# Feed-forward phase: storage of the transposed activations and their row-product forms, placement of the deferred gain-and-bias work, and timing of the summed down-weight additions

A Trainium2 kernel in Tile, reviewed for correctness before it was run.

## The reference

~~~python
import math
import jax, jax.numpy as jnp
from jax import lax
import numpy as np
D_MODEL = 1024
BATCH = 1
SEQ = 256
DEPTH = 1
MEM_LEN = 256
POOL_WIDTH = D_MODEL // 2
POOL_WINDOWS = (2, 4, 8, 16)
POOL_GROUP = POOL_WIDTH // len(POOL_WINDOWS)
ATTN_WIDTH = D_MODEL - POOL_WIDTH
ATTN_HEAD_DIM = 64
ATTN_HEADS = ATTN_WIDTH // ATTN_HEAD_DIM
IN_WIDTH = POOL_WIDTH + 3 * ATTN_WIDTH
MOBA_BLOCK = 256
MOBA_TOPK = 3
Q_CHUNK = 16
XATTN_HEADS = 4
XATTN_HEAD_DIM = D_MODEL // XATTN_HEADS
D_FF = -(-8 * D_MODEL // (3 * 256)) * 256
DEEPNORM_ALPHA = (2.0 * DEPTH) ** 0.25
DEEPNORM_BETA = (8.0 * DEPTH) ** -0.25
LN_EPS = 1e-5
kernel_name = "hymba_pool_moba_deepnorm_layer"
def layer_norm(x, g, b):
    xf = x.astype(jnp.float32)
    mu = jnp.mean(xf, axis=-1, keepdims=True)
    var = jnp.mean(jnp.square(xf - mu), axis=-1, keepdims=True)
    return ((xf - mu) * lax.rsqrt(var + LN_EPS) * g + b).astype(x.dtype)
def multiscale_pool(u, w_pool, pool_scale):
    B_, S_, _ = u.shape
    uf = u.astype(jnp.float32)
    cs = jnp.pad(jnp.cumsum(uf, axis=1), ((0, 0), (1, 0), (0, 0)))
    t = jnp.arange(S_)
    groups = []
    for g, w in enumerate(POOL_WINDOWS):
        sl = slice(g * POOL_GROUP, (g + 1) * POOL_GROUP)
        c_hi = cs[:, 1:, sl]
        c_lo = jnp.pad(cs[:, :S_ + 1 - w, sl], ((0, 0), (w - 1, 0), (0, 0)))
        count = jnp.minimum(t + 1, w).astype(jnp.float32)[None, :, None]
        groups.append((c_hi - c_lo) / count - uf[..., sl])
    pooled = jnp.stack(groups, axis=2)
    mixed = jnp.einsum('bsgc,gcd->bsgd', pooled, w_pool.astype(jnp.float32))
    return (mixed.reshape(B_, S_, POOL_WIDTH) * pool_scale).astype(u.dtype)
def moba_attention(q, k, v):
    B_, S_, H, Dh = q.shape
    nb = -(-S_ // MOBA_BLOCK)
    s_pad = nb * MOBA_BLOCK
    pad = ((0, 0), (0, s_pad - S_), (0, 0), (0, 0))
    q, k, v = [jnp.pad(a, pad).transpose(0, 2, 1, 3) for a in (q, k, v)]
    kb = k.reshape(B_, H, nb, MOBA_BLOCK, Dh)
    vb = v.reshape(B_, H, nb, MOBA_BLOCK, Dh)
    k_mean = jnp.mean(kb.astype(jnp.float32), axis=3)
    topk = min(MOBA_TOPK, nb - 1)
    scale = ATTN_HEAD_DIM ** -0.5
    n_chunks = -(-S_ // Q_CHUNK)
    gather_blocks = jax.vmap(jax.vmap(lambda tab, ix: tab[ix]))
    def chunk_fn(ci):
        q0 = ci * Q_CHUNK
        blk = q0 // MOBA_BLOCK
        qc = lax.dynamic_slice_in_dim(q, q0, Q_CHUNK, axis=2)
        k_own = lax.dynamic_slice_in_dim(k, blk * MOBA_BLOCK, MOBA_BLOCK, axis=2)
        v_own = lax.dynamic_slice_in_dim(v, blk * MOBA_BLOCK, MOBA_BLOCK, axis=2)
        qpos = q0 + jnp.arange(Q_CHUNK)
        kpos = blk * MOBA_BLOCK + jnp.arange(MOBA_BLOCK)
        s_own = jnp.einsum('bhqd,bhkd->bhqk', qc, k_own,
                           preferred_element_type=jnp.float32) * scale
        s_own = jnp.where(kpos[None, :] <= qpos[:, None], s_own, -jnp.inf)
        if topk > 0:
            gate = jnp.einsum('bhqd,bhnd->bhqn', qc.astype(jnp.float32), k_mean)
            gate = jnp.where(jnp.arange(nb) < blk, gate, -jnp.inf)
            _, idx = lax.top_k(gate, topk)
            valid = idx < blk
            k_sel = gather_blocks(kb, idx)
            v_sel = gather_blocks(vb, idx)
            s_sel = jnp.einsum('bhqd,bhqnkd->bhqnk', qc, k_sel,
                               preferred_element_type=jnp.float32) * scale
            s_sel = jnp.where(valid[..., None], s_sel, -jnp.inf)
            s_sel = s_sel.reshape(B_, H, Q_CHUNK, topk * MOBA_BLOCK)
            p = jax.nn.softmax(jnp.concatenate([s_sel, s_own], axis=-1), axis=-1)
            p_sel = p[..., :topk * MOBA_BLOCK].reshape(B_, H, Q_CHUNK, topk, MOBA_BLOCK)
            p_own = p[..., topk * MOBA_BLOCK:]
            o = (jnp.einsum('bhqnk,bhqnkd->bhqd', p_sel.astype(v.dtype), v_sel,
                            preferred_element_type=jnp.float32)
                 + jnp.einsum('bhqk,bhkd->bhqd', p_own.astype(v.dtype), v_own,
                              preferred_element_type=jnp.float32))
        else:
            p_own = jax.nn.softmax(s_own, axis=-1)
            o = jnp.einsum('bhqk,bhkd->bhqd', p_own.astype(v.dtype), v_own,
                           preferred_element_type=jnp.float32)
        return o.astype(q.dtype)
    out = lax.map(chunk_fn, jnp.arange(n_chunks))
    out = out.transpose(1, 0, 3, 2, 4).reshape(B_, n_chunks * Q_CHUNK, H, Dh)
    return out[:, :S_]
def memory_cross_attention(h, mem, w_xq, w_xkv, w_xo):
    B_, S_, D = h.shape
    M = mem.shape[1]
    q = (h @ w_xq).reshape(B_, S_, XATTN_HEADS, XATTN_HEAD_DIM)
    kv = mem @ w_xkv
    k = kv[..., :D].reshape(B_, M, XATTN_HEADS, XATTN_HEAD_DIM)
    v = kv[..., D:].reshape(B_, M, XATTN_HEADS, XATTN_HEAD_DIM)
    s = jnp.einsum('bshd,bmhd->bhsm', q, k,
                   preferred_element_type=jnp.float32) * (XATTN_HEAD_DIM ** -0.5)
    p = jax.nn.softmax(s, axis=-1)
    o = jnp.einsum('bhsm,bmhd->bshd', p.astype(v.dtype), v).reshape(B_, S_, D)
    return o @ w_xo
def swiglu(h, w_gate, w_up, w_down):
    return (jax.nn.silu(h @ w_gate) * (h @ w_up)) @ w_down
def setup_inputs(seed: int = 0) -> dict:
    key = jax.random.key(seed)
    ks = jax.random.split(key, 20)
    f32 = jnp.float32
    nrm = lambda k, shape, s: jax.random.normal(k, shape, f32) * s
    L, D = DEPTH, D_MODEL
    return {
        "x": nrm(ks[0], (BATCH, SEQ, D), 1.0),
        "mem": nrm(ks[1], (BATCH, MEM_LEN, D), 1.0),
        "w_in": nrm(ks[2], (L, D, IN_WIDTH), D ** -0.5),
        "w_pool": nrm(ks[3], (L, len(POOL_WINDOWS), POOL_GROUP, POOL_GROUP), POOL_GROUP ** -0.5),
        "pool_scale": 1.0 + nrm(ks[4], (L, POOL_WIDTH), 0.02),
        "w_out": nrm(ks[5], (L, D, D), D ** -0.5 * DEEPNORM_BETA),
        "ln1_g": 1.0 + nrm(ks[6], (L, D), 0.02),
        "ln1_b": nrm(ks[7], (L, D), 0.02),
        "w_xq": nrm(ks[8], (L, D, D), D ** -0.5),
        "w_xkv": nrm(ks[9], (L, D, 2 * D), D ** -0.5),
        "w_xo": nrm(ks[10], (L, D, D), D ** -0.5 * DEEPNORM_BETA),
        "ln2_g": 1.0 + nrm(ks[11], (L, D), 0.02),
        "ln2_b": nrm(ks[12], (L, D), 0.02),
        "w_gate": nrm(ks[13], (L, D, D_FF), D ** -0.5),
        "w_up": nrm(ks[14], (L, D, D_FF), D ** -0.5),
        "w_down": nrm(ks[15], (L, D_FF, D), D_FF ** -0.5 * DEEPNORM_BETA),
        "ln3_g": 1.0 + nrm(ks[16], (L, D), 0.02),
        "ln3_b": nrm(ks[17], (L, D), 0.02),
    }
def reference(x, mem, w_in, w_pool, pool_scale, w_out, ln1_g, ln1_b, w_xq, w_xkv, w_xo,
              ln2_g, ln2_b, w_gate, w_up, w_down, ln3_g, ln3_b):
    B_, S_, _ = x.shape
    h = x
    for l in range(DEPTH):
        z = h @ w_in[l]
        u = z[..., :POOL_WIDTH]
        q = z[..., POOL_WIDTH:POOL_WIDTH + ATTN_WIDTH].reshape(B_, S_, ATTN_HEADS, ATTN_HEAD_DIM)
        k = z[..., POOL_WIDTH + ATTN_WIDTH:POOL_WIDTH + 2 * ATTN_WIDTH].reshape(B_, S_, ATTN_HEADS, ATTN_HEAD_DIM)
        v = z[..., POOL_WIDTH + 2 * ATTN_WIDTH:].reshape(B_, S_, ATTN_HEADS, ATTN_HEAD_DIM)
        pool_out = multiscale_pool(u, w_pool[l], pool_scale[l])
        attn_out = moba_attention(q, k, v).reshape(B_, S_, ATTN_WIDTH)
        mix = jnp.concatenate([pool_out, attn_out], axis=-1) @ w_out[l]
        h = layer_norm(DEEPNORM_ALPHA * h + mix, ln1_g[l], ln1_b[l])
        h = layer_norm(DEEPNORM_ALPHA * h + memory_cross_attention(h, mem, w_xq[l], w_xkv[l], w_xo[l]),
                       ln2_g[l], ln2_b[l])
        h = layer_norm(DEEPNORM_ALPHA * h + swiglu(h, w_gate[l], w_up[l], w_down[l]),
                       ln3_g[l], ln3_b[l])
    return h
_drawn_inputs = setup_inputs
def setup_inputs(seed=0):
    import zlib
    import numpy as np
    out = dict(_drawn_inputs(seed))
    spreads = {}
    factors = {'pool_scale': 8.0,
     'ln1_b': 2.761,
     'ln2_g': 2.728,
     'ln2_b': 2.769,
     'ln3_g': 2.861,
     'ln3_b': 2.874}
    for name, (base, spread) in spreads.items():
        noise = np.random.default_rng([zlib.crc32(name.encode()), seed]).standard_normal(out[name].shape)
        drawn = base * np.exp(spread * noise) if base else spread * noise
        out[name] = __import__('jax').numpy.asarray(drawn.astype(out[name].dtype))
    for name, factor in factors.items():
        out[name] = (out[name] * factor).astype(out[name].dtype)
    return out
~~~

## The kernel before

This version passed the check below.

Parts that the change does not touch are left out, as marked.

~~~python
from contextlib import ExitStack
import concourse.bass as bass
import concourse.tile as tile
from concourse import mybir
from concourse.masks import make_identity
from concourse._compat import with_exitstack
F32 = mybir.dt.float32
F32R = mybir.dt.float32r
AF = mybir.ActivationFunctionType
OP = mybir.AluOpType
AX = mybir.AxisListType
P = 128
D = 1024
S = 256
T = S // P
KD = D // P
CW = 256
HD = 64
XH = 4
DFF = 2816
FB = DFF // P
NFC = DFF // CW
WINDOWS = (2, 4, 8, 16)
PADW = 16
ALPHA = 2.0 ** 0.25
EPS = 1e-5
NEG = -3.0e38
RAW_BUFS, W_BUFS, LATE_BUFS = 7, 8, 1
A8_BUFS = 11
PR_BUFS = 6
BUSY = 7
MIXED = (2, 0)
CROSSED = (0, 1)
SINGLE = (2, 3, 6, 7)
DOWN = (1, 2, 3, 4, 5, 6, 7, 8, 10, 0, 9)
SUMMED = DOWN[:-2]
LAST = DOWN[-2:]
ROWS = (5, 6)
ALL = slice(None)
CUT = 640
def r32(t):
    return t.bitcast(F32)
class Stream:
# ... lines 44 to 68 left out
    def fetch(self, upto, queue):
        while len(self.raws) < min(upto, len(self.src)):
# ... lines 71 to 76 left out
            else:
                raw = self.raw_pool.tile(self.shape(i), F32, tag="raw", name=f"w{i}r")
# ... lines 79 to 105 left out
    def cast(self):
# ... lines 107 to 114 left out
        if kind in ("last", "acts"):
            _, n, width = shape = self.shape(i)
            both = self.homes_of[kind].tile([P, 2 * n, width], F32R, name=f"w{i}b", tag="a8")
            hi, lo = both[:, :n], both[:, n:]
        else:
            hi, lo = (self.homes_of[kind].tile(self.shape(i), F32R, name=f"w{i}{part}", **tag)
                      for part, tag in zip("hl", tags))
        for group in self.casts.get(i, [[slice(None)]]):
            for s in group:
                nc.scalar.copy(hi[:, :, s], raw[:, :, s])
            if i + 1 in self.fourth:
                self.fetch(i + 2, nc.sync)
# ... lines 127 to 133 left out
    def low(self):
        if self.unsplit:
            i, hi, lo, s = self.unsplit.pop(0)
            self.nc.vector.tensor_sub(lo[:, :, s], self.raws[i][:, :, s], r32(hi[:, :, s]))
            self.fetch_ahead()
    def prepare(self, upto):
# ... lines 140 to 171 left out
):
    nc = tc.nc
    cp = ctx.enter_context(tc.tile_pool(name="const", bufs=1))
    dram = ctx.enter_context(tc.tile_pool(name="dram", bufs=1, space=bass.MemoryType.DRAM))
    rp = ctx.enter_context(tc.tile_pool(name="raw", bufs=RAW_BUFS, side="right"))
    wp = ctx.enter_context(tc.tile_pool(name="weights", bufs=W_BUFS))
    ap = ctx.enter_context(tc.tile_pool(name="acts", bufs=A8_BUFS))
    sp = ctx.enter_context(tc.tile_pool(name="small", bufs=3))
    pa = ctx.enter_context(tc.tile_pool(name="pacc", bufs=4, space=bass.MemoryType.PSUM))
    pb = ctx.enter_context(tc.tile_pool(name="pmisc", bufs=4, space=bass.MemoryType.PSUM))
    ctx.enter_context(tc.manual_schedule())
    early = ctx.enter_context(ExitStack())
    ep = early.enter_context(tc.tile_pool(name="early", bufs=1))
    def a8(name, dt=F32):
        return ap.tile([P, KD, S], dt, tag="a8", name=name)
    def bank(name):
        return pb.tile([P, 512], F32, tag="b", name=name)
    def accbank(name):
        return pa.tile([P, 512], F32, tag="acc", name=name)
# ... lines 191 to 210 left out
    mix_z = dram.tile([P, 2, len(MIXED), 512], F32, name="mix_z")
    mix_w = dram.tile([P, len(MIXED), 512], F32, name="mix_w")
# ... lines 213 to 222 left out
    xo_z = dram.tile([P, 2, len(CROSSED), 512], F32, name="xo_z")
    xo_w = dram.tile([P, len(CROSSED), 512], F32, name="xo_w")
# ... lines 225 to 234 left out
    gs_z = dram.tile([P, 2, KD // 2, 512], F32, name="gs_z")
    gs_w = dram.tile([P, KD // 2, 512], F32, name="gs_w")
    c_gu, c_gs = {}, [{} for _ in range(KD // 2)]
    for c in range(NFC):
        if c not in ROWS:
            c_gu[c] = ws.add(w_gu[c], 4)
        elif c == ROWS[0]:
            for j in range(KD // 2):
                c_gs[j]["y"] = ws.add(w_gs[:, 0:2, j, :], 1)[0]
# ... lines 244 to 247 left out
    sum_z = dram.tile([P, 2, len(SUMMED), 512], F32, name="sum_z")
    sum_w = dram.tile([P, len(SUMMED), 512], F32, name="sum_w")
# ... lines 250 to 261 left out
    xt = ap.tile([P, T, D], F32, tag="a8", name="xt")
    class Both:
        def __init__(self, name):
            self.tiles = [ap.tile([P, KD // 2, 2, S], F32R, tag="a8", name=f"{name}{i}") for i in range(2)]
# ... lines 266 to 274 left out
    def load_x():
        for t in range(T):
            nc.sync.dma_start(xt[:, t, :], x[t * P:(t + 1) * P, :])
    xr = a8("xr")
    home = [ap.tile([P, 4, 512], F32, tag="a8", name=f"wr{i}") for i in range(2)]
    ws.homes = [home[0][:, n:n + 1, :] for n in range(4)]
# ... lines 281 to 286 left out
    def load_mem():
        mr.append(a8("mr"))
        nc.sync.dma_start(mr[0], mem_t)
    def split_mem(k):
        split(*mT.parts(k, 4), mr[0][:, k:k + 4, :])
    pool_w = ep.tile([P, 4 * P + 4], F32, name="pool_w")
# ... lines 293 to 296 left out
    def load_norm(tag, i, v):
        def load():
            if i not in gbs:
                gbs[i] = ap.tile([P, 2, D], F32, tag="a8", name=f"gb{i}")
# ... lines 301 to 311 left out
    def load_first():
        gbs[1] = ap.tile([P, 2, D], F32, tag="a8", name="gb1")
# ... lines 314 to 319 left out
    turned = cp.tile([P, 2, KD], F32, name="turned")
# ... lines 321 to 329 left out
    THIRD = len(SUMMED) // 3
# ... lines 331 to 339 left out
    def add_to(dst, src):
        nc.gpsimd.dma_start(dst, src, accum_op=OP.add, max_dma_last_dim=8192)
    def add_quarters(i):
        js = slice(i * THIRD, (i + 1) * THIRD)
        add_to(sum_z[:, :, js], w_sum[:, 2:4, js])
        add_to(sum_w[:, js], sum_z[:, 1, js])
    ident = cp.tile([P, P], F32, name="ident")
    nc.vector.memset(ident, 0.0)
    make_identity(nc, ident, nomemset=True)
    ident_r = cp.tile([P, P], F32R, name="ident_r")
    nc.vector.tensor_copy(ident_r, ident)
    tri = ep.tile([P, S], F32, name="tri")
    nc.vector.memset(tri, 0.0)
    nc.gpsimd.affine_select(
        out=tri[:, P:], in_=tri[:, P:], compare_op=OP.is_ge, fill=NEG, base=0,
        pattern=[[-1, P]], channel_multiplier=1,
    )
    cnt = ep.tile([P, PADW], F32, name="cnt")
    nc.gpsimd.iota(cnt, pattern=[[1, PADW]], base=1, channel_multiplier=0,
                   allow_small_or_imprecise_dtypes=True)
    mhalf = cp.tile([P, 96], F32, name="mhalf")[:, 0:1]
    nc.vector.memset(mhalf, -0.5)
    upad = ep.tile([P, 4, PADW + S], F32, name="upad")
    nc.vector.memset(upad[:, :, :PADW], 0.0)
    fac = ep.tile([P, 4, PADW], F32, name="fac")
# ... lines 365 to 420 left out
    def split(h, l, ps):
        nc.scalar.copy(h, ps)
        nc.vector.tensor_sub(l, ps, r32(h))
    def split_scaled(h, l, ps, scale):
        nc.scalar.mul(h, ps, scale)
        nc.vector.scalar_tensor_tensor(l, ps, scale, r32(h), op0=OP.mult, op1=OP.subtract)
    def transpose_tok(dst, tok, t, k0, copy=None):
        ps = bank("tp")
        for k in range(4):
# ... lines 430 to 432 left out
        split(*dst.parts(k0, 4, ts), y)
        if copy is not None:
            nc.scalar.copy(copy[:, k0:k0 + 4, ts], y)
    def transpose_unit(dst, tok, t, k0, y):
        ps = bank("tp")
# ... lines 438 to 443 left out
        hi, lo = dst.parts(k0, 4, slice(t * P, (t + 1) * P))
        nc.scalar.copy(hi, y)
        yield
        nc.vector.tensor_sub(lo, y, r32(hi))
    qkT = a8("qkT")
    qT, kT = qkT[:, 0:4, :], qkT[:, 4:8, :]
    def keep_busy(n):
# ... lines 451 to 455 left out
    def keep_qk(i):
# ... lines 457 to 460 left out
        else:
            nc.scalar.copy(dst, ps[:, S:])
            nc.vector.tensor_add(dst, ps[:, :S], dst)
    def product_qk(k):
# ... lines 465 to 517 left out
    nc.vector.tensor_copy(x0_hi, xr[:, 0, :])
    nc.vector.tensor_sub(x0_lo, xr[:, 0, :], r32(x0_hi))
    ws.prepare(2)
    split_xt(1, 1)
# ... lines 522 to 526 left out
    def exps(dst, src, mx, sign=1.0):
        sm = sp.tile([P, 2], F32, name="sm", bufs=6)
        for j in range(2):
            nc.scalar.activation(dst[:, j, :], src[:, j, :], AF.Exp, bias=mx[:, j:j + 1], scale=sign,
                                 accum_out=sm[:, j:j + 1])
        return sm
    def scaled(dst, sm):
        nc.vector.reciprocal(sm, sm)
        for j in range(2):
            nc.vector.tensor_scalar(dst[:, j, :], dst[:, j, :], sm[:, j:j + 1], None, op0=OP.mult)
    def negmax(src):
        mx = sp.tile([P, 2], F32, name="mx", bufs=6)
# ... lines 539 to 541 left out
    def scores(hq, t):
# ... lines 543 to 551 left out
        for j in range(2):
            pr = sp.tile([P, 2, S], F32, name="pr", bufs=PR_BUFS)[:, :, :w]
            mx = sp.tile([P, 2], F32, name="mx", bufs=6)
# ... lines 555 to 558 left out
            probs[hq, t, j] = pr
        for pr, sm in todo:
            scaled(pr, sm)
    cT = ap.tile([P, 2, 4, S], F32R, tag="a8", name="cT")
    forms = ap.tile([P, len(MIXED), 8, P], F32, tag="a8", name="forms")
# ... lines 564 to 573 left out
    def mix_forms(i):
        t = ap.tile([P, 2, 8, P], F32R, tag="a8", name=f"mix{i}")
        mixed[i] = t[:, 0], t[:, 1]
        split(*mixed[i], forms[:, i])
    def probs_t(hp):
# ... lines 579 to 585 left out
        sb = sp.tile([P, 2, 512], F32, name="sb", tag="pair", bufs=3)
        s0, s1 = sb[:, :, :S], sb[:, :, S:S + P]
        nc.vector.tensor_copy(s0, p0)
        nc.scalar.copy(s1, p1)
        pts[hp] = s0, s1
    vt = sp.tile([P, T, 512], F32, name="vt", tag="pair", bufs=3)
    def attend(hp):
# ... lines 593 to 600 left out
        if lo is None:
            nc.scalar.copy(hi, po[:, :S])
        else:
            split(hi, lo, po[:, :S])
    sums = {}
    def windows(c):
        cur, n = upad[:, 2 * c:2 * c + 2, :], 1
        for j, g in enumerate((2 * c, 2 * c + 1)):
            while n < WINDOWS[g]:
                nxt = ep.tile([P, 2, PADW + S], F32, name="win", bufs=4)
                nc.gpsimd.tensor_add(nxt[:, j:, 2 * n - 1:], cur[:, j:, 2 * n - 1:], cur[:, j:, n - 1:PADW + S - n])
                cur, n = nxt, 2 * n
            sums[g] = cur[:, j, :]
            nc.gpsimd.tensor_mul(sums[g][:, PADW:2 * PADW], sums[g][:, PADW:2 * PADW], fac[:, g, :])
    def pool_diff(g):
        pl = upad[:, g, PADW:]
        nc.vector.scalar_tensor_tensor(pl, sums[g][:, PADW:], 1.0 / WINDOWS[g], pl, op0=OP.mult, op1=OP.subtract)
    def mix_pool(g):
# ... lines 619 to 622 left out
        if lo is not None:
            nc.vector.scalar_tensor_tensor(lo, pm[:, :S], psc[:, g:g + 1], r32(hi),
                                           op0=OP.mult, op1=OP.subtract)
    def do_v():
# ... lines 627 to 629 left out
        for piece in pieces:
            nc.scalar.copy(vt[:, piece[0], :], acc[piece])
    def do_u():
        for c in range(2):
            pss = [accbank("pu") for _ in range(2)]
            yield from proj_both(pss, c_u[c], xT)
            for f, ps in enumerate(pss):
                y = upad[:, 2 * c + f, PADW:]
                nc.scalar.copy(y, ps[:, S:])
                nc.vector.tensor_add(y, ps[:, :S], y)
            windows(c)
            if c == 0:
                add_to(mix_w, mix_z[:, 1])
    xkT = (a8("xkTh", F32R), a8("xkTl", F32R))
    def split_both(hi, lo, left, pss):
        for f, ps in enumerate(pss):
            nc.scalar.copy(hi[:, f], ps[:, :S])
        for f, ps in enumerate(pss):
            nc.vector.tensor_sub(left[:, f], ps[:, :S], r32(hi[:, f]))
        for f, ps in enumerate(pss):
            nc.vector.tensor_add(lo[:, f], ps[:, S:], left[:, f])
    def do_xk():
        for c in range(4):
            pss = [accbank("pxk") for _ in range(2)]
            yield from proj_both(pss, c_xk[c], mT, KD if c else 4)
            left = sp.tile([P, 2, S], F32, name="xkl", tag="pr", bufs=PR_BUFS)
# ... lines 656 to 686 left out
    mix_pool(1)
    add_forms(forms, nc.gpsimd)
    pool_diff(2)
    run(xk, 8)
# ... lines 691 to 703 left out
    late = ctx.enter_context(tc.tile_pool(name="late", bufs=LATE_BUFS))
    rows_of = {}
    class Norm:
        def __init__(self, i, t, tok, dst=None):
            self.i, self.tok = i, tok
            if i not in rows_of:
                rows_of[i] = ap.tile([P, T, D], F32, tag="a8", name=f"r{i}")
            self.r = rows_of[i][:, t, :]
            self.dst = self.r if dst is None else dst
            self.st = sp.tile([P, 4, 6], F32, name="st")
# ... lines 714 to 726 left out
        def stats(self):
            self.mv = sp.tile([P, 2], F32, name="mv")
            nc.vector.bn_aggr(self.mv, self.st[:, :self.n, :])
            self.rs = sp.tile([P, 1], F32, name="rs")
            nc.gpsimd.tensor_tensor(self.rs, self.mv[:, 1:2], mhalf, op=OP.pow)
        def centre(self, c0, c1, src=None):
            s = slice(c0, c1)
# ... lines 734 to 743 left out
        def add_bias(self, c0, c1):
            s = slice(c0, c1)
            nc.gpsimd.tensor_add(self.dst[:, s], self.dst[:, s], gb["b", self.i][:, s])
        def unit(self):
            for c0, c1 in HALVES:
# ... lines 749 to 764 left out
    HALVES = ((0, 512), (512, D))
    PIECES = tuple((t, *half) for t in range(T) for half in HALVES)
# ... lines 767 to 770 left out
    h1 = ap.tile([P, T, D], F32, tag="a8", name="h1")
    PLAN = {"y": ((0, 2, 2), (1, 3, 7)), "z": ((1, 5, 5), (0, 7, 4)), "w": ((0, 4, 3), (1, 6, 6))}
# ... lines 773 to 788 left out
    class Shared:
        def __init__(self, norms, m):
            self.norms, self.m = norms, m
            self.sums = [sp.tile([P, 512], F32, name=name, tag="pr", bufs=PR_BUFS) for name in ("m1", "u2", "u3")]
# ... lines 793 to 798 left out
        def parts(self, *rows):
            m, (m1, u2, u3) = self.m, self.sums
            lower, upper = HALVES
            if 0 in rows:
                nc.scalar.copy(m1, m[1])
                self.residual(0, lower, m[1])
                nc.vector.tensor_add(u2, m[6], m1)
# ... lines 806 to 850 left out
    xv = [ap.tile([P, T, D], F32R, tag="a8", name=f"xv{i}") for i in range(2)]
# ... lines 852 to 867 left out
    def do_xq(h):
        pss = [(bank if h == 0 else accbank)("pxq") for _ in range(2)]
        yield from proj_both(pss, c_xq[h], h1T)
        xqT[h] = hi, lo = [sp.tile([P, 2, S], F32R, name=f"xq{i}", tag="pr", bufs=PR_BUFS) for i in range(2)]
        left = sp.tile([P, 2, S], F32, name="xql", tag="pr", bufs=PR_BUFS)
        for f, ps in enumerate(pss):
            nc.scalar.mul(hi[:, f], ps[:, :S], 256 ** -0.5)
            nc.vector.scalar_tensor_tensor(left[:, f], ps[:, :S], 256 ** -0.5, r32(hi[:, f]),
                                           op0=OP.mult, op1=OP.subtract)
            nc.vector.scalar_tensor_tensor(lo[:, f], ps[:, S:], 256 ** -0.5, left[:, f],
                                           op0=OP.mult, op1=OP.add)
    def xscores(h, home=None):
# ... lines 880 to 886 left out
        pr = sp.tile([P, 2, S], F32, name="xpr", tag="pr", bufs=PR_BUFS)
        xpr[h] = pr, exps(pr, ps, negmax(ps))
    def xscaled(h):
        pr, sm = xpr[h]
        scaled(pr, sm)
        xpr[h] = pr
    def xprobs_t(h, home=None):
        pp = (home or bank("xpt")).rearrange("p (s t) -> p s t", s=2)
        for s in range(2):
            for t in range(T):
                nc.tensor.transpose(pp[:, s, t * P:(t + 1) * P], xpr[h][:, t, s * P:(s + 1) * P], ident)
        st = sp.tile([P, 2, 2, S], F32R, name="xst", tag="pair", bufs=3)
        xpt[h] = st[:, 0], st[:, 1]
        split(*xpt[h], pp)
    def xattend(h, home=None):
        po = (home or bank("xo")).rearrange("p (d t) -> p d t", d=2)
        for dd in range(2):
            for s in range(2):
                c = h * 256 + dd * P
                three(po[:, dd, :], pair(xv, ALL, s, slice(c, c + P)), pair(xpt[h], ALL, s), s == 0, s == 1)
        if h in CROSSED:
            q = sp.tile([P, 8, P], F32, name="xforms", tag="pair", bufs=3)
            nc.scalar.copy(q[:, 0:4].rearrange("p (d t) s -> p d (t s)", d=2), po)
            add_forms(q)
            t = ap.tile([P, 2, 8, P], F32R, tag="a8", name=f"cross{h}")
            crossed[h] = t[:, 0], t[:, 1]
            formed[h] = q
            return
        if not others:
            others.append(ap.tile([P, 2, 4, S], F32R, tag="a8", name="others"))
        j = 2 * (h - len(CROSSED))
        split(others[0][:, 0, j:j + 2, :], others[0][:, 1, j:j + 2, :], po)
    ws.widen("late", late)
    ws.widen("last", late)
    ws.widen("acts", ap)
    ws.widen("acts", ap)
    xq = [do_xq(h) for h in range(XH)]
    run(xq[0], 3)
    ws.held = True
    run(xq[0])
    add_to(gs_z, w_gs[:, 2:4])
    ws.apart = True
    def more(n=1):
        for _ in range(n):
            ws.more()
            ws.low()
    more()
    run(xq[1], 7)
    ws.more()
    xscores(0)
    ws.low()
    xscaled(0)
    more()
    run(xq[1])
    add_to(gs_w, gs_z[:, 1])
    run(xq[2], 3)
    xprobs_t(0)
    more()
    run(xq[2], 4)
    ws.more()
    xscores(1)
    ws.low()
    xscaled(1)
    run(xq[2])
    xattend(0)
    run(xq[3], 3)
    xprobs_t(1)
    split(*crossed[0], formed[0])
    more()
    run(xq[3], 4)
    ws.more()
    xscores(2)
    ws.low()
    xscaled(2)
    run(xq[3], 5)
    xattend(1)
    run(xq[3])
    split(*crossed[1], formed[1])
    homes = [bank(f"x{i}") for i in range(4)]
    xm = {n: accbank(f"x{n}") for n in (2, 3, 5, 7)} | {1: homes[3], 4: homes[2], 6: homes[0], 0: homes[1]}
    def products(j, what, at):
        number = c_xo[j][what]
        ws.prepare(number + 1)
        hi, lo = ws.tiles[number]
        for half, n, form in at:
            three(xm[n], pair(crossed[j], ALL, form), (hi[:, half], lo[:, half]), j == 0, True, True)
    def other(k):
        return others[0][:, 0, k], others[0][:, 1, k]
    def first_rows(k, *pieces):
        return proj_rows({p: xm[2 + PIECES.index(p)] for p in pieces}, [c_xone[k]], lambda _: other(k), pieces,
                         False, True, False, True)
    h2T = Both("h2T")
    h2f = a8("h2f")
    h2 = ap.tile([P, T, D], F32, tag="a8", name="r2")
    rows_of[2] = h2
    norms = [Norm(2, t, h1[:, t, :]) for t in range(T)]
    shared = Shared(norms, xm)
    products(0, "y", PLAN["y"])
    ws.used += 1
    products(0, "o", [(0, 1, 0)])
    xprobs_t(2, homes[0])
    ws.more()
    products(0, "z", PLAN["z"][:1])
    xscores(3, homes[1])
    ws.low()
    xscaled(3)
    more(2)
    products(1, "y", PLAN["y"])
    products(1, "o", [(1, 1, 0)])
    ws.used += 2
    products(1, "z", PLAN["z"][:1])
    products(0, "w", PLAN["w"][1:])
    xprobs_t(3, homes[1])
    more()
    xattend(2, homes[2])
    products(1, "w", PLAN["w"][1:])
    first = shared.parts(0)
    next(first)
    xattend(3, homes[1])
    run(first)
    more()
    for k in range(2):
        run(first_rows(k, *PIECES[:2]))
    more()
    warm = sp.tile([P, 40], F32, name="warm", bufs=1)[:, 0:1]
    nc.scalar.activation(warm, mhalf, AF.Silu, bias=0.0, scale=1.0)
    norm, second = norms[0], shared.parts(1)
    for piece in PIECES[:2]:
        for k in (2, 3):
            run(first_rows(k, piece))
        add(norm, *piece[1:], xm[2 + PIECES.index(piece)])
        norm.measure(*piece[1:])
    for j in range(2):
        products(j, "z", PLAN["z"][1:])
    ws.used += 2
    norm.stats()
    next(second)
    norm.unit()
    def last_rows():
        for j in range(2):
            products(j, "w", PLAN["w"][:1])
        ws.used += 2
        for piece, n in zip(PIECES[2:], (4, 0)):
            yield from proj_rows({piece: xm[n]}, c_xone, other, [piece], n == 0, True, piece == PIECES[-1], True)
            yield piece, xm[n]
    xo = last_rows()
    norm = norms[1]
    run(second)
    run(xo, 3)
    lower = transpose_unit(h2T, h2[:, 0, :], 0, 0, h2f)
    next(lower)
    add(norm, *HALVES[0], until(xo)[1])
    run(lower)
    norm.measure(*HALVES[0])
    run(xo, 2)
    upper = transpose_unit(h2T, h2[:, 0, :], 0, 4, h2f)
    next(upper)
    add(norm, *HALVES[1], until(xo)[1])
    norm.measure(*HALVES[1])
    run(upper)
    norm.stats()
    for half in HALVES:
        norm.centre(*half)
        norm.scale(*half)
    run(xo)
    ws.apart = False
    gT, shared = {}, []
    def gated_parts(c):
        if c in SUMMED:
            t = (late if c == 8 else ap).tile([P, 2, 8, P], F32R, tag="a8", name=f"g{c}")
            gT[c] = t[:, 0], t[:, 1]
            return
        if not shared:
            shared.append(ap.tile([P, 2, 8, P], F32R, tag="a8", name="go"))
        j = LAST.index(c)
        gT[c] = tuple(shared[0][:, n, 4 * j:4 * j + 4] for n in range(2))
    def gated_pair(c, k, t):
        return pair(gT[c], ALL, 2 * k + t)
    sg0 = sp.tile([P, T, CW], F32, name="sg", tag="pr", bufs=PR_BUFS)
    def gated_row(t, ps):
        sg = sg0[:, t, :]
        nc.scalar.activation(sg, ps[:, :CW], AF.Silu, bias=0.0, scale=1.0)
        nc.vector.tensor_mul(sg, sg, ps[:, CW:])
    def gated_t():
        pt = bank("pgt").rearrange("p (f t) -> p f t", f=2)
        for t in range(T):
            for f in range(2):
                nc.tensor.transpose(pt[:, f, t * P:(t + 1) * P], sg0[:, t, f * P:(f + 1) * P], ident)
        gated_parts(0)
        split(gT[0][0], gT[0][1], pt.rearrange("p f (t s) -> p (f t) s", t=T))
    class Gated:
        def __init__(self, c, pss):
            self.c, self.pss = c, pss
            self.forms = sp.tile([P, 8, P], F32, name="sq", tag="pair", bufs=3)
            gate = self.forms[:, 0:4].rearrange("p (f t) s -> p f (t s)", f=2)
            self.sums = [gate, sp.tile([P, 2, S], F32, name="sg", tag="pr", bufs=PR_BUFS)]
        def add(self):
            for i, y in enumerate(self.sums):
                for f in range(2):
                    ps = self.pss[2 * i + f]
                    nc.scalar.copy(y[:, f, :], ps[:, S:])
                    nc.vector.tensor_add(y[:, f, :], ps[:, :S], y[:, f, :])
        def multiply(self):
            gate, up = self.sums
            nc.scalar.activation(gate, gate, AF.Silu, bias=0.0, scale=1.0)
            nc.vector.tensor_mul(gate, gate, up)
        def split(self):
            gated_parts(self.c)
            hi, lo = gT[self.c]
            q, n = self.forms, 4
            if self.c in SUMMED:
                n = 8
                add_forms(q)
            split(hi[:, :n], lo[:, :n], q[:, :n])
    def make_forms():
        q = h2f.rearrange("p (j f) (t s) -> p j f t s", f=2, t=2)
        at = {(f, t): q[:, :, f, t] for f in range(2) for t in range(2)}
        nc.vector.tensor_sub(at[1, 1], at[0, 1], at[1, 1])
        yield
        nc.vector.tensor_sub(at[0, 1], at[0, 0], at[0, 1])
        yield
        nc.vector.tensor_sub(at[0, 0], at[1, 1], at[0, 0])
        yield
        nc.vector.tensor_add(at[1, 0], at[1, 0], at[0, 0])
        yield
        for j in (0, 4):
            hi, lo = (y[:, j:j + 4] for y in extra)
            nc.scalar.copy(hi, h2f[:, j:j + 4])
            yield
            nc.vector.tensor_sub(lo, h2f[:, j:j + 4], r32(hi))
            yield
    FORM_AT = {6: (0, 0), 4: (0, 1), 7: (1, 0), 5: (1, 1)}
    def row_form(j, form):
        if form < 4:
            return h2T.pair(2 * j + form // 2, slice(form % 2 * P, (form % 2 + 1) * P))
        f, t = FORM_AT[form]
        return pair(extra, ALL, 2 * j + f, slice(t * P, (t + 1) * P))
    class Rows:
        def __init__(self):
            self.m = {n: accbank(f"g{n}") for n in (1, 2, 6, 7)}
            self.begun = set()
        def products(self):
            at = {"y": ((0, 2, 2), (1, 3, 7)), "z": ((0, 7, 4), (1, 5, 5)), "w": ((1, 6, 6), (0, 4, 3))}
            lasts = len(c_gs) - 1
            for j, numbers in enumerate(c_gs):
                if j in (0, lasts):
                    order = [("o", 0, 0), ("o", 1, 0)] * (j == 0) + [(w, 0, i) for i in range(2) for w in
                                                                    ("ywz" if j == 0 else "wzy")]
                else:
                    order = [(w, 0, i) for w in ("yowz" if j % 2 == 0 else "ywz") for i in range(2)]
                    order = [(w, i, 0) if w == "o" else (w, 0, i) for w, _, i in order]
                n_done = 0
                for what, i, k in order:
                    half, n, form = (i, 1, 0) if what == "o" else at[what][k]
                    number = numbers[what]
                    ws.prepare(number + 1)
                    hi, lo = ws.tiles[number]
                    if n not in self.m:
                        self.m[n] = bank(f"g{n}")
                    three(self.m[n], row_form(j + i if what == "o" else j, form), (hi[:, half], lo[:, half]),
                          n not in self.begun, True, True)
                    self.begun.add(n)
                    n_done += 1
                    if j not in (0, lasts) and n_done % 2 == 0:
                        ws.used += 1
                    if n_done == len(order) and j in (0, lasts):
                        ws.used += len(numbers)
                    if j == lasts:
                        self.leave(n)
                    ws.next()
                    yield
                if j == lasts - 1:
                    self.leave(1)
        def leave(self, n):
            m = self.m[n]
            if n == 1:
                self.sums = [sp.tile([P, 512], F32, name=f"row{i}", tag="pr", bufs=PR_BUFS) for i in range(4)]
                self.rows = ((self.sums[0], self.sums[1]), (self.sums[3], self.sums[2]))
            gate, up, u3, gate1 = self.sums
            if n == 1:
                nc.scalar.copy(gate, m)
            if n == 6:
                nc.vector.tensor_add(up, m, gate)
            if n == 7:
                nc.vector.tensor_add(u3, m, up)
            if n == 2:
                nc.vector.tensor_add(gate, m, gate)
                nc.scalar.activation(gate, gate, AF.Silu, bias=0.0, scale=1.0)
            if n == 4:
                nc.vector.tensor_add(gate1, m, u3)
                nc.scalar.activation(gate1, gate1, AF.Silu, bias=0.0, scale=1.0)
            if n == 5:
                nc.vector.tensor_sub(u3, m, u3)
                nc.vector.tensor_sub(up, m, up)
            if n == 3:
                nc.vector.tensor_add(up, m, up)
        def multiply(self):
            for gate, up in self.rows:
                nc.vector.tensor_mul(gate, gate, up)
        def transposed(self):
            self.pt = []
            for i in range(len(ROWS)):
                pt = bank("pgt").rearrange("p (f t s) -> p f t s", f=2, t=T)
                for f in range(2):
                    for t in range(T):
                        c = (2 * i + f) * P
                        nc.tensor.transpose(pt[:, f, t], self.rows[t][0][:, c:c + P], ident)
                self.pt.append(pt)
        def split(self):
            for c, pt in zip(ROWS, self.pt):
                q = sp.tile([P, 8, P], F32, name="sq", tag="pair", bufs=3)
                nc.scalar.copy(q[:, 0:4].rearrange("p (f t) s -> p f t s", f=2), pt)
                gated_parts(c)
                add_forms(q)
                split(*gT[c], q)
    first = [bank("pg") for t in range(T)]
    gu0 = proj_n({0: first[0]}, c_gu[0], h2T, False)
    run(gu0, 7)
    transpose_tok(h2T, h2[:, 1, :], 1, 0, h2f)
    run(gu0)
    ws.narrow("last")
    ws.narrow("acts")
    ws.ahead -= 1
    ws.ahead -= 1
    gated_row(0, first[0])
    transpose_tok(h2T, h2[:, 1, :], 1, 4, h2f)
    ws.held = False
    run(proj_n({1: first[1]}, c_gu[0], h2T))
    gated_row(1, first[1])
    left, rows, later = None, None, norms[0].vectors()
    extra = [a8(f"extra{i}", F32R) for i in range(2)]
    more_forms = make_forms()
    for c in range(1, NFC):
        if c == ROWS[0]:
            run(more_forms)
            rows = Rows()
            gu = rows.products()
            run(gu, 3)
            left.multiply()
            run(gu, 3)
            left.split()
            run(gu, 16)
            ws.held = True
            run(gu)
            ws.held = False
            left = rows
        if c in ROWS:
            continue
        pss = [(accbank if c % 2 else bank)("pg") for _ in range(4)]
        if c == 3:
            ws.ahead += 1
            ws.widen("spare", sp)
            for i in range(2):
                add_quarters(i)
        if c == 7:
            add_quarters(2)
        gu = proj_both(pss, c_gu[c], h2T, KD if c < NFC - 3 else 4)
        run(gu, 2)
        if left:
            left.multiply()
        run(gu, 2)
        if c < ROWS[0]:
            run(more_forms, 2)
        if left and left is rows:
            run(gu, 3)
            left.transposed()
            left.split()
        elif left:
            left.split()
            run(later, 2)
        else:
            run(gu, 4)
            gated_t()
        if c >= 2:
            run(gu, 7)
            ws.held = True
        run(gu)
        left = Gated(c, pss)
        left.add()
        ws.held = False
    ws.next()
    def store(t, y, c0, c1, queue=nc.sync):
        queue.dma_start(out[t * P:(t + 1) * P, c0:c1], y[:, c0:c1])
    m = {n: accbank(f"m{n}") for n in (1, 2, 3, 5)}
    m |= {n: bank(f"m{n}") for n in (7, 6, 4, 0)}
    begun = set()
    def into(n, y, w, cols=ALL, ps=None):
        three((m[n] if ps is None else ps)[:, cols], y, w, n not in begun, True, True)
        begun.add(n)
    def summed(c):
        nxt = SUMMED[min(SUMMED.index(c) + 1, len(SUMMED) - 1)]
        plan = {"y": ((0, c, 2, 2), (1, c, 3, 7)), "z": ((1, c, 5, 5), (0, c, 7, 4)),
                "w": ((0, c, 4, 3), (1, c, 6, 6)), "o": ((0, c, 1, 0), (1, nxt, 1, 0))}
        order = c_dn[c]
        if c == SUMMED[-1]:
            plan["o"], order = plan["o"][:1], "ozwy"
        for what in order:
            number = c_dn[c][what]
            ws.prepare(number + 1)
            for half, of, n, form in plan[what]:
                into(n, pair(gT[of], ALL, form), tuple(a[:, half] for a in ws.tiles[number]))
                ws.next()
                yield
            ws.used += 1
            ws.next()
    QUARTERS = {2: (0, 0, 512), 3: (0, 512, D), 4: (1, 0, 512), 0: (1, 512, D)}
    def pieces():
        for group in (((2, 0, 512),), ((3, 0, 512),), ((4, 0, 512),), ((0, 0, 256),), ((0, 256, 512),)):
            n, c0, c1 = group[0]
            ps = accbank("acc")[:, :c1 - c0] if c0 else None
            for part in rest if c0 else ():
                nc.tensor.matmul(ps, ident_r, part, start=part is rest[0], stop=False, skip_group_check=True)
            for c in LAST:
                for k, number in enumerate(c_dn[c]):
                    ws.prepare(number + 1)
                    for n, c0, c1 in group:
                        t, first, _ = QUARTERS[n]
                        w = pair(ws.tiles[number], ALL, 0, slice(first + c0, first + c1))
                        if ps is None:
                            into(n, gated_pair(c, k, t), w, slice(c0, c1))
                        else:
                            three(ps, gated_pair(c, k, t), w, False, True, True)
                    yield
            for n, *_ in group:
                yield m[n] if ps is None else ps
    def down():
        for c in SUMMED:
            yield from summed(c)
    dn = down()
    run(dn, 2)
    left.multiply()
    run(dn, 1)
    left.split()
    run(dn)
    norms = [Norm(3, t, h2[:, t, :]) for t in range(T)]
    Shared(norms, m).combine(0, 1)
    rest = [sp.tile([P, CW], F32R, name=f"rest{i}", tag="pr", bufs=PR_BUFS) for i in range(2)]
    nc.scalar.copy(rest[0], norms[1].r[:, 768:])
    dn = pieces()
    norm = norms[0]
    for half in HALVES:
        add(norm, *half, until(dn))
        norm.measure(*half)
    nc.vector.tensor_sub(rest[1], norms[1].r[:, 768:], r32(rest[0]))
    norm.stats()
    for half in HALVES:
        norm.centre(*half)
    for half in HALVES:
        norm.scale_rows(*half)
        norm.add_bias(*half)
    store(0, norm.r, 0, D)
    norm = norms[1]
    add(norm, *HALVES[0], until(dn))
# ... lines 1340 to 1348 left out
    diag = sp.tile([P, P], F32, name="diag", tag="pr", bufs=PR_BUFS)
# ... lines 1350 to 1354 left out
    store(1, norm.r, 0, 512)
    nc.scalar.copy(norm.r[:, CUT:], ps)
    store(1, norm.r, CUT, D, nc.scalar)
    norm.scale(512, CUT)
    store(1, norm.r, 512, CUT)
    run(dn)
_INS = ["x", "x_t", "mem_t", "w_qkv", "w_u", "w_pool", "w_out", "w_mix", "ln1", "w_xq", "w_xk",
        "w_xkv", "w_xo", "w_xs", "ln2_g", "ln2_b", "ln2_t", "w_gu", "w_gs", "w_down", "w_sum", "ln3_g", "ln3_b"]
def kernel(**inputs):
# ... lines 1364 to 1392 left out
    given["w_xs"] = quarters(given["w_xo"], CROSSED)
    cs = slice(ROWS[0] * CW, (ROWS[-1] + 1) * CW)
    both = np.concatenate([given["w_gate"][:, cs], given["w_up"][:, cs]], axis=1)
    given["w_gs"] = quarters(both, range(KD // 2))
    for name in _INS:
        a = np.ascontiguousarray(given[name])
        arrays[f"in_{name}"] = a
        args.append(nc.dram_tensor(f"in_{name}", a.shape, mybir.dt.from_np(a.dtype), kind="ExternalInput").ap())
    args.append(nc.dram_tensor("out_0", (S, D), F32, kind="ExternalOutput").ap())
# ... lines 1402 to 1406 left out
~~~

## The change

The low halves of the row-product forms are written over the fp32 buffer they are computed from, so the feed-forward phase needs one `extra` tile instead of two. The second third of the DRAM weight sums moves from chunk 3 into the row-product phase. A small GpSimd copy that reads chunk 4's gated result holds it back until then. The deferred gain and bias of the first row tile of `h2` moves behind the row products, away from the chunks where the forms are built.

~~~diff
--- before.py
+++ after.py
@@ -975,9 +975,10 @@
     def first_rows(k, *pieces):
         return proj_rows({p: xm[2 + PIECES.index(p)] for p in pieces}, [c_xone[k]], lambda _: other(k), pieces,
                          False, True, False, True)
     h2T = Both("h2T")
-    h2f = a8("h2f")
+    h2r = a8("h2f", F32R)
+    h2f = r32(h2r)
     h2 = ap.tile([P, T, D], F32, tag="a8", name="r2")
     rows_of[2] = h2
     norms = [Norm(2, t, h1[:, t, :]) for t in range(T)]
     shared = Shared(norms, xm)
@@ -1109,12 +1110,11 @@
         yield
         nc.vector.tensor_add(at[1, 0], at[1, 0], at[0, 0])
         yield
         for j in (0, 4):
-            hi, lo = (y[:, j:j + 4] for y in extra)
-            nc.scalar.copy(hi, h2f[:, j:j + 4])
+            nc.scalar.copy(extra[0][:, j:j + 4], h2f[:, j:j + 4])
             yield
-            nc.vector.tensor_sub(lo, h2f[:, j:j + 4], r32(hi))
+            nc.vector.tensor_sub(h2r[:, j:j + 4], h2f[:, j:j + 4], r32(extra[0][:, j:j + 4]))
             yield
     FORM_AT = {6: (0, 0), 4: (0, 1), 7: (1, 0), 5: (1, 1)}
     def row_form(j, form):
         if form < 4:
@@ -1213,9 +1213,9 @@
     ws.held = False
     run(proj_n({1: first[1]}, c_gu[0], h2T))
     gated_row(1, first[1])
     left, rows, later = None, None, norms[0].vectors()
-    extra = [a8(f"extra{i}", F32R) for i in range(2)]
+    extra = [a8("extra", F32R), h2r]
     more_forms = make_forms()
     for c in range(1, NFC):
         if c == ROWS[0]:
             run(more_forms)
@@ -1224,8 +1224,11 @@
             run(gu, 3)
             left.multiply()
             run(gu, 3)
             left.split()
+            gate = sp.tile([P, 2], F32, name="sm", bufs=6)
+            nc.gpsimd.tensor_copy(gate, r32(gT[ROWS[0] - 1][1][:, 0, 0:2]))
+            add_quarters(1)
             run(gu, 16)
             ws.held = True
             run(gu)
             ws.held = False
@@ -1235,10 +1238,9 @@
         pss = [(accbank if c % 2 else bank)("pg") for _ in range(4)]
         if c == 3:
             ws.ahead += 1
             ws.widen("spare", sp)
-            for i in range(2):
-                add_quarters(i)
+            add_quarters(0)
         if c == 7:
             add_quarters(2)
         gu = proj_both(pss, c_gu[c], h2T, KD if c < NFC - 3 else 4)
         run(gu, 2)
@@ -1250,11 +1252,13 @@
         if left and left is rows:
             run(gu, 3)
             left.transposed()
             left.split()
+            run(later, 2)
         elif left:
             left.split()
-            run(later, 2)
+            if c > ROWS[-1]:
+                run(later, 2)
         else:
             run(gu, 4)
             gated_t()
         if c >= 2:
~~~

## The check

The check is the build for the chip, then a run in the instruction-level simulator with its race detector on. The run must end, and the outputs must be finite and agree with the reference within bounds. The ways it can end:

A. it passes
B. a data race: two accesses to the same memory (SBUF, PSUM or DRAM) that nothing orders, a PSUM bank conflict among them
C. a semaphore race: a wait that different increments can meet, or an increment or clear that is not ordered with a wait and can change what the wait sees
D. deadlock or hang: instructions wait on each other for ever, whether the build finds the cycle, the simulator stops, or the run times out
E. NaN or inf turns up in an output or on the way
F. wrong values: finite, but they differ from the reference by more than the check allows
G. a read of memory that was never written or still holds another tile's data, or an access out of bounds
H. the build refuses the kernel: no space, an operand or instruction that the hardware rules do not allow, or a check of the builder such as low-precision accumulation
I. the chip stops the program with an error

## The review, before the run

**1. Slots of tag `a8` (11). This is the place to trust least.**
- `gb2`, the layer-2 gain and bias tile, now lives until `later` has finished. Now it is called at c = 7, 8, 9, 10.
- At c = 4: `go`, g1–g3, two `h2T`, `h2`, `h2r`, `extra`, `gb2` make 10.
- At c = 5, g4 makes 11, which still fits. This count is essential. The new GpSimd copy waits for g4, and `later` stands behind that copy in the code. A twelfth tile here would close a cycle.
- At c = 7 the row products are done, so `extra` and `h2r` are free. `go`, g1–g6, two `h2T`, `h2`, `gb2` make 11.
- At c = 8, `left.split()` first writes g7. If `vectors()` has four steps (multiply and add per half), only two have run, so g7 would be the twelfth tile. Its slot must come from `gb2`, whose last readers are issued just after, by `run(later, 2)`.
- `add_bias` is on GpSimd. If the multiply is too, those steps depend on nothing in g7. They can go ahead while ScalarE waits, and the cost is a stall.
- If the multiply is on VectorE, it queues behind g7's `tensor_sub` and locks. The body of `vectors()` is not shown, so this stays open.

**2. fp32 and float32r in one tile.**
- `h2f = r32(h2r)` is written as F32 by the transposes and `make_forms`, then overwritten as F32R by `tensor_sub(h2r[:, j:j + 4], h2f[:, j:j + 4], ...)`. Matmuls read it as F32R.
- The last writer of every byte the matmul reads is an F32R write, covering j = 0..3 and 4..7, so the rounding is right.
- A builder check that looked at every writer of the tile, rather than the last, could object. In the code shown, earlier splits write into separate F32R tiles, so this idiom is new here.
- Viewing a whole tile through `r32` already occurs with `r32(rest[0])`.

**3. In-place subtraction.** Output and first input are the same addresses with the same 4-byte elements. The Trainium skill's "VectorE: DVE Perf Modes" page gives fp32 `tensor_tensor` only the 1× mode, so no split-port overlap arises. The high copy of each half into `extra[0]` precedes the subtraction and is ordered through the shared tile. Safe.

**4. Readers of the overwritten buffer.** `make_forms` yields 8 times. Two steps at each of c = 1..4 cover them, and `run(more_forms)` precedes `Rows()`. Nothing reads `h2f` as fp32 afterwards. `row_form` for form ≥ 4 reads `extra`, and both members are `[P, KD, S]`. Safe.

**5. `add_quarters(1)`.** It covers SUMMED positions 3:6, chunks 4, 5, 6. The down weights that read `sum_z` and `sum_w` come after all gate/up weights in the stream. The third call, still at c = 7, already met that deadline with positions 6:9. The second accumulate reads what the first wrote through tracked DRAM tiles. Safe.

**6. The gate copy.** `gT[ROWS[0] - 1]` is `gT[4]`, set by the `left.split()` just above. Slice `[:, 0, 0:2]` is `[P, 2]` and matches `gate`. Tag `sm` has 6 buffers and its earlier users are finished. SBUF to SBUF on GpSimd is legal.

**7. Steps of `later`.** There were 12 opportunities and now there are 8. One row tile in two halves needs about 4. `h2` row 0 is next read by `Norm(3, ...)`, after c = 10. Its transposes were finished before the loop. Probably complete.

**8. PSUM.** No bank, accumulation flag or evacuation changes.

The arithmetic and data order hold. What remains is whether g7 may wait for `gb2`, and whether the mixed-dtype tile is accepted. The GpSimd reading of `later` makes the first a stall, which is the likelier case.

Chances: A 0.48, B 0.02, C 0.01, D 0.27, E 0.01, F 0.05, G 0.03, H 0.12, I 0.01.

Forecast: A

## The result

The version deadlocked.

~~~text
DeadlockException: Deadlock detected!
Tile w120r_3048 (needed by I-3049, InstDMACopy from kernel.py::80) is waiting for a slot of tag 'raw' of pool 'raw' (bufs=7); all of that tag's slots are held by w113r_2864, w114r_2874, w115r_2886, w116r_2952, w117r_2966, w118r_2980, w119r_3008.
Tile g7_3028 (needed by I-3032, InstTensorCopy from kernel.py::422) is waiting for a slot of tag 'a8' of pool 'acts' (bufs=11); all of that tag's slots are held by g1_2339, g2_2457, g3_2579, g4_2693, g5_2920, g6_2928, gb2_1251, go_2246, h2T0_1827, h2T1_1828, r2_1830.
Tile pg_3217 (needed by I-3226, InstMatmult from kernel.py::377) is waiting for a slot of tag 'b' of pool 'pmisc' (bufs=4); all of that tag's slots are held by pg_3000, pg_3001, pg_3002, pg_3003.
If the tiles on a line above must be live at the same time, raise bufs= for their tag or give some of them another tag.
  line 1406, in kernel: with tile.TileContext(nc) as tc:
~~~

## The repair

A later version passed the same check. Against the failing version:

~~~diff
--- before.py
+++ after.py
@@ -970,20 +970,19 @@
         hi, lo = ws.tiles[number]
         for half, n, form in at:
             three(xm[n], pair(crossed[j], ALL, form), (hi[:, half], lo[:, half]), j == 0, True, True)
     def other(k):
         return others[0][:, 0, k], others[0][:, 1, k]
     def first_rows(k, *pieces):
         return proj_rows({p: xm[2 + PIECES.index(p)] for p in pieces}, [c_xone[k]], lambda _: other(k), pieces,
                          False, True, False, True)
     h2T = Both("h2T")
-    h2r = a8("h2f", F32R)
-    h2f = r32(h2r)
+    h2f = a8("h2f")
     h2 = ap.tile([P, T, D], F32, tag="a8", name="r2")
     rows_of[2] = h2
     norms = [Norm(2, t, h1[:, t, :]) for t in range(T)]
     shared = Shared(norms, xm)
     products(0, "y", PLAN["y"])
     ws.used += 1
     products(0, "o", [(0, 1, 0)])
     xprobs_t(2, homes[0])
     ws.more()
@@ -1105,21 +1104,22 @@
         nc.vector.tensor_sub(at[1, 1], at[0, 1], at[1, 1])
         yield
         nc.vector.tensor_sub(at[0, 1], at[0, 0], at[0, 1])
         yield
         nc.vector.tensor_sub(at[0, 0], at[1, 1], at[0, 0])
         yield
         nc.vector.tensor_add(at[1, 0], at[1, 0], at[0, 0])
         yield
         for j in (0, 4):
-            nc.scalar.copy(extra[0][:, j:j + 4], h2f[:, j:j + 4])
+            hi, lo = (y[:, j:j + 4] for y in extra)
+            nc.scalar.copy(hi, h2f[:, j:j + 4])
             yield
-            nc.vector.tensor_sub(h2r[:, j:j + 4], h2f[:, j:j + 4], r32(extra[0][:, j:j + 4]))
+            nc.vector.tensor_sub(lo, h2f[:, j:j + 4], r32(hi))
             yield
     FORM_AT = {6: (0, 0), 4: (0, 1), 7: (1, 0), 5: (1, 1)}
     def row_form(j, form):
         if form < 4:
             return h2T.pair(2 * j + form // 2, slice(form % 2 * P, (form % 2 + 1) * P))
         f, t = FORM_AT[form]
         return pair(extra, ALL, 2 * j + f, slice(t * P, (t + 1) * P))
     class Rows:
         def __init__(self):
@@ -1208,19 +1208,19 @@
     ws.narrow("acts")
     ws.ahead -= 1
     ws.ahead -= 1
     gated_row(0, first[0])
     transpose_tok(h2T, h2[:, 1, :], 1, 4, h2f)
     ws.held = False
     run(proj_n({1: first[1]}, c_gu[0], h2T))
     gated_row(1, first[1])
     left, rows, later = None, None, norms[0].vectors()
-    extra = [a8("extra", F32R), h2r]
+    extra = [pool.tile([P, KD, S], F32R, tag="a8", name=f"extra{i}") for i, pool in enumerate((late, ap))]
     more_forms = make_forms()
     for c in range(1, NFC):
         if c == ROWS[0]:
             run(more_forms)
             rows = Rows()
             gu = rows.products()
             run(gu, 3)
             left.multiply()
             run(gu, 3)
@@ -1247,23 +1247,21 @@
         if left:
             left.multiply()
         run(gu, 2)
         if c < ROWS[0]:
             run(more_forms, 2)
         if left and left is rows:
             run(gu, 3)
             left.transposed()
             left.split()
-            run(later, 2)
+            run(later)
         elif left:
             left.split()
-            if c > ROWS[-1]:
-                run(later, 2)
         else:
             run(gu, 4)
             gated_t()
         if c >= 2:
             run(gu, 7)
             ws.held = True
         run(gu)
         left = Gated(c, pss)
         left.add()
~~~

## Which parts matter

Each of these was run through the same check:

- only the part of the repair at lines 1114 to 1116 (from `nc.scalar.copy(extra[0][:, j:j + 4], h2f[:, j:j + 4])`) of the failing version: deadlocked, as before
- only the part of the repair at lines 1217 to 1217 (from `extra = [a8("extra", F32R), h2r]`) of the failing version: was refused by the build ("  line 1406, in kernel: with tile.TileContext(nc) as tc:")
- only the part of the repair at lines 1256 to 1260 (from `run(later, 2)`) of the failing version: was refused by the build ("DOES NOT COMPILE: [INTERNAL_ERROR] [NCC_INLA001] Unhandled exception with message: === BIR verification failed === / Reason: Instruction output is consumed by FP32r matmult I-2685 but is not rounded to FP32r / Instruction: I-2038")
- the repair without its part at lines 979 to 980 (from `h2r = a8("h2f", F32R)`) of the failing version: passed the check
- the repair without its part at lines 1256 to 1260 (from `run(later, 2)`) of the failing version: deadlocked, as before

## Why

**The fault.** The change moved the remaining readers of `gb2` behind the first write of a tile that needs its slot. The lines are `run(later, 2)` in the `left is rows` branch, and `if c > ROWS[-1]:` with `run(later, 2)` placed after `left.split()`.

**Code order.**
- At c = 7, `left.split()` writes g5 and g6, then `run(later, 2)` issues two steps of `norms[0].vectors()`.
- At c = 8, `left.split()` first writes g7. This is the waiter: I-3032 comes from line 422, the `nc.scalar.copy(h, ps)` of `split`.
- Only then does the second `run(later, 2)` issue further steps. These hold the remaining `gb2` readers, so `gb2` is the holder.

**The count.** At g7 the tag `a8` holds `go`, g1 to g6, `h2T0`, `h2T1`, `r2` and `gb2`: eleven of eleven, as the tool lists. The gated tiles wait for the down products, `h2T` for the remaining gate and up products, and `r2` for `Norm(3, ...)`. Only `gb2` could free a slot before then. Its release needs readers that the code places after g7, and under `tc.manual_schedule()` they are held behind g7's work on their engine, so the ring closes.

The other two lines of the message follow from this. The banks `pg_3000` to `pg_3003` belong to c = 8, the even trip whose `pss` is allocated just before g7. `Gated(8).add` evacuates them, behind the stuck `split`. `pg_3217` is the next even trip that uses `bank`, c = 10. The raw tiles most likely back up because the casts are `nc.scalar.copy` work behind the same ScalarE copy.

**How far `later` reaches.** The earlier version called `run(later, 2)` at c = 2, 3 and 4, before it wrote g4. At g7 it would have needed twelve `a8` tiles had `gb2` still been held, and it passed. Two steps before g7 deadlock. So the last `gb2` reader lies between the third and sixth step.

**The repair.** `run(later)` at c = 7 drains the generator before g7 is written. It cures the deadlock, because holder and waiter change places. Alone, it let the build go on to BIR verification. The repair without it deadlocked as before.

**A second fault, hidden by the first.** With the deadlock gone, the build refused an instruction output "consumed by FP32r matmult I-2685 but is not rounded to FP32r". The likely tile is `h2r`, written as fp32 through `h2f` and then read by matmuls through `extra[1]`. Line 1217 gives the low half its own tile, with the other `extra` tile in `late`, so the `a8` count does not grow. Lines 1114 to 1116 send the subtraction there. On their own they change nothing, since `extra[1]` is still `h2r`, and that run deadlocked. Line 1217 alone was refused. It leaves `extra[1]` unwritten, though the message shown does not name the reason.

Undoing lines 979 to 980 was not needed to cure either fault, as the repair passes without that part. The `gate` copy and the moved `add_quarters(1)` remain in the passing version.

**Not settled.** The engine on which the remaining `gb2` readers run, and so which queue holds them behind g7, is not shown. Nor is it shown which line issues I-2038.

## On a chip

Nothing would reach a chip, because the deadlock is raised while the kernel is built, at the exit of `tile.TileContext(nc)`, and the hidden second fault is also a build refusal. This rests on the tool messages. No run or skill page shows what a chip would do with either.

## The review in hindsight

The review named the cause but chose A. It counted eleven holders at c = 7, made g7 the twelfth at c = 8 if `vectors()` has four steps, and stated that its slot "must come from `gb2`, whose last readers are issued just after, by `run(later, 2)`". The tool then listed g7 as the waiter and `gb2` among its eleven holders.

The step that went wrong is the choice at the end: "The GpSimd reading of `later` makes the first a stall, which is the likelier case." It took the branch in which readers later in the code run ahead of the blocked write and release the slot. The review's other branch, a multiply on VectorE, led to the deadlock. The body of `vectors()` is left out, so the engine could not be checked. The printed order was enough to weigh D higher, however. Under `tc.manual_schedule()`, `left.split()` stands before `run(later, 2)`, and the version that passed had called `run(later, 2)` three times before g7, against once here.

Section 2 stated that the last writer of every byte the matmul reads is an F32R write, and no run contradicts that. It also named the risk: "A builder check that looked at every writer of the tile, rather than the last, could object." The run with only the `run(later)` part was refused for an unrounded FP32r operand. The number I-2038 is lower than that of `go_2246`, so it most likely comes before the F32R subtraction, as an earlier writer would. The review put H at 0.12.

## What to carry to other kernels

When work is deferred, list the tiles it keeps alive and recount the tag at each first write it now passes. If a count exceeds `bufs` under `tc.manual_schedule()`, issue the holder's last readers before the waiter's first write, raise `bufs=` or give some of the tiles another tag. Readers issued after the waiter did not release the slot here. When fp32 writes and an FP32r matmul share one tile, the build may refuse it, as it most likely did here; a separate rounded tile passed. After one build error is cleared, look for a second one that it hid.
